# A change to a kernel

A Trainium2 kernel in raw Bass. Each change is traced through the code before it is run; then its result is given, and at the end why.

## The inputs

From the reference program:

~~~python
D_MODEL = 1024
BATCH = 1
SEQ = 256
DEPTH = 1
GRID_W = 64
CTX_LEN = 256
N_MIXERS = 2
N_HEADS = 16
HEAD_DIM = D_MODEL // N_HEADS
NA_MAX_ROWS = 8
NA_COLS = 16
POOL_SIZES = (2, 4, 8, 16)
N_POOL_GROUPS = len(POOL_SIZES)
POOL_GROUP_DIM = D_MODEL // N_POOL_GROUPS
N_EXPERTS = 32
TOP_K = 4
D_EXPERT = D_MODEL
SWIGLU_LIMIT = 7.0
SWIGLU_ALPHA = 1.702
RMS_EPS = 1e-6
N_ATTN_LAYERS = (DEPTH + N_MIXERS - 1) // N_MIXERS
N_POOL_LAYERS = DEPTH // N_MIXERS
kernel_name = 'hybrid_natten_pool_moe_dit'
_drawn_inputs = setup_inputs
def setup_inputs(seed: int = 0) -> dict:
    key = jax.random.key(seed)
    ks = jax.random.split(key, 20)
    f32 = jnp.float32
    D = D_MODEL
    nrm = lambda k, shape, s: jax.random.normal(k, shape, f32) * s
    return {
        'x': nrm(ks[0], (BATCH, SEQ, D), 1.0),
        'c': nrm(ks[1], (BATCH, D), 1.0),
        'ctx': nrm(ks[2], (BATCH, CTX_LEN, D), 1.0),
        'c_ctx': nrm(ks[3], (D,), 1.0),
        'ada_w': nrm(ks[4], (DEPTH, D, 6 * D), 0.5 * D ** -0.5),
        'ada_b': nrm(ks[5], (DEPTH, 6 * D), 0.02),
        'norm_g': 1.0 + nrm(ks[6], (DEPTH, 4, D), 0.05),
        'na_w_qkv': nrm(ks[7], (N_ATTN_LAYERS, D, 3 * D), D ** -0.5),
        'na_w_o': nrm(ks[8], (N_ATTN_LAYERS, D, D), D ** -0.5),
        'na_rpb': nrm(ks[9], (N_ATTN_LAYERS, N_HEADS, 2 * NA_MAX_ROWS - 1, 2 * NA_COLS - 1), 0.1),
        'pool_w': nrm(ks[10], (N_POOL_LAYERS, N_POOL_GROUPS, POOL_GROUP_DIM, POOL_GROUP_DIM), POOL_GROUP_DIM ** -0.5),
        'pool_b': nrm(ks[11], (N_POOL_LAYERS, N_POOL_GROUPS, POOL_GROUP_DIM), 0.02),
        'pool_scale': 1.0 + nrm(ks[12], (N_POOL_LAYERS, D), 0.1),
        'moe_w_router': nrm(ks[13], (DEPTH, D, N_EXPERTS), D ** -0.5),
        'moe_b_router': nrm(ks[14], (DEPTH, N_EXPERTS), 0.01),
        'moe_w_up': nrm(ks[15], (DEPTH, N_EXPERTS, D, 2 * D_EXPERT), D ** -0.5),
        'moe_b_up': nrm(ks[16], (DEPTH, N_EXPERTS, 2 * D_EXPERT), 0.02),
        'moe_w_down': nrm(ks[17], (DEPTH, N_EXPERTS, D_EXPERT, D), D_EXPERT ** -0.5),
        'moe_b_down': nrm(ks[18], (DEPTH, N_EXPERTS, D), 0.02),
    }
def setup_inputs(seed=0):
    import zlib
    import numpy as np
    out = dict(_drawn_inputs(seed))
    spreads = {}
    factors = {'na_rpb': 4.332, 'moe_b_up': 8.0, 'moe_b_down': 8.0, 'moe_b_router': 2.778}
    for name, (base, spread) in spreads.items():
        noise = np.random.default_rng([zlib.crc32(name.encode()), seed]).standard_normal(out[name].shape)
        drawn = base * np.exp(spread * noise) if base else spread * noise
        out[name] = __import__('jax').numpy.asarray(drawn.astype(out[name].dtype))
    for name, factor in factors.items():
        out[name] = (out[name] * factor).astype(out[name].dtype)
    return out
~~~

## The kernel

This version passes the check below. Parts that the changes do not touch are left out, as marked.

~~~python
from contextlib import ExitStack
import concourse.bass as bass
import numpy as np
from concourse import mybir
from concourse.alu_op_type import AluOpType as ALU
F32 = mybir.dt.float32
F32R = mybir.dt.float32r
BF16 = mybir.dt.bfloat16
I32 = mybir.dt.int32
ACT = mybir.ActivationFunctionType
AX = mybir.AxisListType
P = 128
D = 1024
TOK = 256
CTX = 256
KC = D // P
# ... lines 17 to 19 left out
E, TOPK = 32, 4
SLOTS = 64
TWICE = (6, 14, 22)
HALVES = (2, 4, 9, 11, 17, 19, 26, 28)
HALF_SLOTS = SLOTS // 2
SMALL_SHARE = TOK * TOPK * len(HALVES) // (E - 2)
MAX_EXTRA = SMALL_SHARE // (HALF_SLOTS + 1) + (TOK * TOPK - SMALL_SHARE) // (SLOTS + 1) + 1
# ... lines 27 to 35 left out
HALF = 512
# ... lines 37 to 51 left out
def build(nc, x, c, ctx_in, c_ctx, ada_w, ada_b, norm_g, w_qkv, w_o, rpb, w_router, b_router,
          w_up, b_up, w_down, b_down, out):
    with ExitStack() as st:
# ... lines 55 to 59 left out
        def sem(name):
            return st.enter_context(nc.semaphore(name))
        pair = [st.enter_context(nc.psum_tensor(f"pair{i}", [P, 2, HALF], F32)) for i in range(4)]
        bank = [pair[i // 2][:, i % 2, :] for i in range(8)]
# ... lines 64 to 66 left out
        tokens = sb("tokens", [P, 4, D])
        extra = sb("extra", [P, 3 * D])
# ... lines 69 to 81 left out
        h2 = q_mem[:, :].rearrange("p (t d) -> p t d", t=2)
        v_round = also("v_round", [P, 4 * D])
        v_mem = sb("v_mem", [P, 4 * D])
# ... lines 85 to 102 left out
        late_high = also("late_high", [P, 4 * D])
        late = sb("late", [P, 4 * D])
        for i in range(4):
            mod_high.append(also("mod_high", [P, D]) if i == 3 else late_high[:, D * i:D * i + D])
            mod.append(sb("mod", [P, D]) if i == 3 else late[:, D * i:D * i + D])
        gate1, shift2, scale2, gate2 = mod
        h_high = [m.rearrange("p (k t) -> p k t", k=2) for m in (mod_high[0], mod_high[1], mod_high[2], mod_high[3][:, :])]
        probs = [extra[:, 512 * i:512 * i + 512] for i in range(4)]
        mod_rows = [extra[:, 2048 + HALF * g:2048 + HALF * g + HALF] for g in range(2)]
        gain_high = late_high[:, 3 * D:4 * D]
        adab = sb("adab", [P, 2, HALF])
# ... lines 114 to 121 left out
        small = pT_mem[:, 0:12 * E].rearrange("p (i e) -> p i e", e=E)
        pick = pT_mem[:, 384:512].rearrange("p (t s) -> p t s", t=2)
# ... lines 124 to 127 left out
        ones = sb("ones", [P, P])
        before = sb("before", [P, P])
        pmod = sb("pmod", [P, 1])
        slot_no = sb("slot_no", [P, 2, SLOTS])
# ... lines 132 to 143 left out
        rstd = sb("rstd", [P, 8, 2])
# ... lines 145 to 150 left out
        xe = hT_mem[:, 0:HALF]
# ... lines 152 to 155 left out
        rank_e, gate_e2 = small[:, 6:8, :], small[:, 4:6, :]
# ... lines 157 to 165 left out
        bsel = tables[0:3 * E, 640:640 + SLOTS // 2].bitcast(BF16)
        gate_slot = sb("gate_slot", [P, 1])
        zeros = sb("zeros", [1, P + HALF], BF16)
# ... lines 169 to 192 left out
        consts = sem("consts")
        dve_step = sem("dve_step")
        adab_zero = sem("adab_zero")
        c_sig, c_silu, c_T, cond_ready = sem("c_sig"), sem("c_silu"), sem("c_T"), sem("cond_ready")
        rows_ready, bc_done = sem("rows_ready"), sem("bc_done")
        sums_done, v_zero, w_rounded = sem("sums_done"), sem("v_zero"), sem("w_rounded")
        ssq_ready, ms_ready, rstd_ready = sem("ssq_ready"), sem("ms_ready"), sem("rstd_ready")
        mod_ready, tr_done, tr_act = sem("mod_ready"), sem("tr_done"), sem("tr_act")
        proj_done, proj_act, proj_dve = sem("proj_done"), sem("proj_act"), sem("proj_dve")
        bias_ready, bias_used = sem("bias_ready"), sem("bias_used")
        s_done, max_ready, exp_ready = sem("s_done"), sem("max_ready"), sem("exp_ready")
        sum_inv, prob_ready, pT_done, pT_ready = sem("sum_inv"), sem("prob_ready"), sem("pT_done"), sem("pT_ready")
        o_done, o_ready = sem("o_done"), sem("o_ready")
        wo_done, x1_ready, h2_ready = sem("wo_done"), sem("x1_ready"), sem("h2_ready")
        in_rows, colsT_done, wr_ready, logit0_done, logit0_ready = sem("in_rows"), sem("colsT_done"), sem("wr_ready"), sem("logit0_done"), sem("logit0_ready")
        x1T_done, x1T_ready, logit_done = sem("x1T_done"), sem("x1T_ready"), sem("logit_done")
# ... lines 209 to 214 stand in the diff
        owner_ready, rT_done, rT_ready, tables_done = sem("owner_ready"), sem("rT_done"), sem("rT_ready"), sem("tables_done")
        tables_ready, rank_ready, bsel_ready, bup_split = sem("tables_ready"), sem("rank_ready"), sem("bsel_ready"), sem("bup_split")
        xe_ready, xeT_done = sem("xe_ready"), sem("xeT_done")
        pick_ready, comb_ready = sem("pick_ready"), sem("comb_ready")
        gather_done, xT_ready, combT_done, combT_ready = sem("gather_done"), sem("xT_ready"), sem("combT_done"), sem("combT_ready")
        glu_done, glu_ready, lin_ready = sem("glu_done"), sem("glu_ready"), sem("lin_ready")
        sig_ready, pre_ready, act_ready = sem("sig_ready"), sem("pre_ready"), sem("act_ready")
        aT_low, aT_high, aT_dve, aT_act = sem("aT_low"), sem("aT_high"), sem("aT_dve"), sem("aT_act")
        y_ready, y_split, slot_gates = sem("y_ready"), sem("y_split"), sem("slot_gates")
        lin_done, y_done = sem("lin_done"), sem("y_done")
        heavy_ready, heavy_counted, over_ready = sem("heavy_ready"), sem("heavy_counted"), sem("over_ready")
        part_done, acc_done = sem("part_done"), sem("acc_done")
        gated, fin_ready = sem("gated"), sem("fin_ready")
        def chunk_here(eng, n):
            twice = any(n % RING in chunks for chunks in ADA0_CHUNKS)
            eng.wait_ge(slot_in[n % RING], 16 * (n // RING + 1 + twice))
# ... lines 231 to 234 left out
        def tiles(b):
            rows = HALF_SLOTS if isinstance(b, int) and b < FIXED and PLACE_OF[b] in HALVES else SLOTS
            return P // rows, rows, D * rows // P
        def place_in_ring(q):
            return q - (q > OUTSIDE)
        def outside_columns(k, n):
            if k < 2:
                return hT_mem[:, 2048 + D * k + HALF * n:2048 + D * k + HALF * n + HALF]
            if k == 2:
                return bdown_mem[:, HALF * n:HALF * n + HALF]
            return hT_mem[:, HALF:2 * HALF] if n == 0 else v_mem[:, 3072:3584]
# ... lines 246 to 267 left out
        def step_columns(s):
            return slot_of(step_chunk(s)), slice(D * (s % 2), D * (s % 2) + D)
# ... lines 270 to 279 left out
        def two_rows(b):
            return by_row(q_mem[:, HALF * b:HALF * b + HALF])
# ... lines 282 to 287 left out
        def wpair(n, i):
            return ring[:, slot_of(n + i // 2), D * (i % 2):D * (i % 2) + D]
        def load_bias(eng, h):
            s = h % BIAS_SLOTS
            for half in range(2):
                first = (h * RPB_ROWS + 5 - half) * RPB_COLS + 15 - (GRID_W - 1)
                src = bass.AP(rpb.tensor, first, [[1, GRID_W], [RPB_COLS, BIAS_ROWS], [1, GRID_W]])
                dst = bias[64 * half:64 * half + 64, s, :]
# ... lines 296 to 308 left out
        def _(sp):
# ... lines 310 to 313 left out
            def source(n):
                if n in QQ:
                    return qkv_2k[QQ.index(n), :, :, 0:D]
                if n < VV:
                    return qkv_2k[n - KK, :, :, D:2 * D]
                if n < ADA1:
                    half, k4 = (n - VV) // 2, (n - VV) % 2
                    return qkv_4k[k4, :, :, 2 * D + HALF * half:2 * D + HALF * half + HALF]
# ... lines 322 to 326 left out
            def load_modulation(x, i):
                n = ADA0_CHUNKS[x][i]
                rows = ada_w[0].rearrange("(i k p) n -> i p k n", p=P, k=4)[i]
                for kind in range(2):
                    c0 = D * kind + TOK * x
# ... lines 332 to 370 left out
            def spread(g):
                sp.wait_ge(mod_rows_ready, g + 1)
                for j in range(4):
                    row = mod[2 * g + j // 2][:, HALF * (j % 2):HALF * (j % 2) + HALF]
# ... lines 375 to 380 left out
            def load_outside(pieces):
                rows = down_4k[0, 1].rearrange("p (k n) -> p k n", k=4)
                for k in pieces:
                    for n in range(1 if k < 3 else 2):
                        c = slice(HALF * n, HALF * n + HALF) if k == 3 else slice(0, D)
                        home = (hT_mem[:, 2048 + D * k:2048 + D * k + D] if k < 2 else bdown_mem if k == 2
# ... lines 387 to 405 left out
            load_chunk(0, 2, 0)
            spread(1)
            sp.wait_ge(s_done, DUOS)
            load_chunk(0, 3, 0)
            sp.wait_ge(bias_used, DUOS)
            load_chunk(0, 4, 0)
            for g in range(2):
                sp.wait_ge(in_mod[g], 256)
            sp.wait_ge(in_rows, 64)
            load_outside((2,))
            sp.wait_ge(bup_split, 1)
            sp.wait_ge(expert_in[0], 16)
            load_chunk(SECOND, 0, 1)
            for j in range(1, 3):
                sp.wait_ge(ring_free, ADA1 + 2 * j)
                sp.wait_ge(expert_in[j], 16)
# ... lines 422 to 428 stand in the diff
            sp.wait_ge(tables_ready, 1)
            for p in range(2, FIXED_PLACES):
                b = PLACE_OF.index(p)
                load_expert(sp.value_load(whose_i[0:1, b:b + 1], min_val=0, max_val=E - 1), p)
                if p == 2:
                    sp.wait_ge(outside_in, 5 * 16)
                    sp.wait_ge(ring_free, EXP + PER)
                    sp.dma_start(bdown, b_down[0]).then_inc(in_bdown, 16)
            last_block = number_of_blocks(sp)
            with sp.Fori(FIXED, last_block) as b:
                e = sp.value_load(whose_i[0:1, bass.ds(b, 1)], min_val=0, max_val=E - 1)
                for j in range(PER - 1):
                    sp.wait_ge(ring_free, b * PER + (EXP + PER * (FIXED_PLACES - FIXED - 1) + j + 1))
                    if j != UPS - 1:
                        load_chunk(e, j, FIXED_PLACES)
                        continue
                    for half, landed in enumerate((expert_in[j], last_up_in)):
                        n = slice(2 * D * half, 2 * D * half + 2 * D)
# ... lines 447 to 449 left out
                for half, landed in enumerate((expert_in[PER - 1], last_in)):
                    n = slice(2 * D * half, 2 * D * half + 2 * D)
                    rows = down_4k[bass.ds(e, 1), 1].rearrange("a p n -> (a p) n")
                    sp.dma_start(expert_chunk(FIXED_PLACES, PER - 1)[:, n], rows[:, n]).then_inc(landed, 16)
            for t in range(2):
                for i in range(2):
                    h = slice(HALF * i, HALF * i + HALF)
# ... lines 457 to 460 left out
        def _(pool):
            g = nc.gpsimd
            n = 0
            g.memset(ones[:, :], 1.0).then_inc(pool_step, 1)
# ... lines 465 to 467 left out
            g.iota(slot_no[:, :, :], [[0, 2], [1, SLOTS]], base=1, channel_multiplier=0,
# ... lines 469 to 480 left out
            g.affine_select(out=before[:, :], in_=ones[:, :], compare_op=ALU.is_gt, fill=0.0, base=0,
                            pattern=[[1, P]], channel_multiplier=-1).then_inc(consts, 1)
            def powers(k, cols):
                pool.wait_ge(ms_ready, k + 1)
                g.tensor_tensor(rstd[:, k, 0:cols], ms[:, k, 0:cols], neghalf[:, 0:1].to_broadcast([P, cols]),
                                ALU.pow).then_inc(rstd_ready, 1)
            pool.wait_ge(adab_zero, 1)
            b0 = ada_b[0][0:2 * D].rearrange("(s x j n) -> s j x n", s=2, x=4, j=2)
# ... lines 489 to 494 left out
            pool.wait_ge(rstd_ready, 1)
# ... lines 496 to 503 left out
            g.tensor_scalar(qcol[:, :], qcol[:, :], -float(WIN // 2), 0.0, ALU.add, ALU.max).then_inc(pool_step, 1)
            pool.wait_ge(pool_step, 6)
            g.tensor_scalar(qcol[:, :], qcol[:, :], float(GRID_W - WIN), 0.0, ALU.min, ALU.add).then_inc(pool_step, 1)
# ... lines 507 to 512 left out
            g.tensor_tensor(wmask[:, :], wtmp[:, 0, :], wtmp[:, 1, :], ALU.add).then_inc(pool_step, 1)
# ... lines 514 to 522 left out
            for g_, j, i in ((0, 0, 1), (0, 1, 1), (1, 0, 2), (1, 1, 2), (1, 2, 3), (1, 3, 3)):
                h = slice(HALF * (j % 2), HALF * (j % 2) + HALF)
                pool.dma_start(gain_rows[32 * j:32 * j + 32, g_, :],
                               norm_g[0][i:i + 1, h].to_broadcast([32, HALF])).then_inc(in_gain, 16)
            def mask_bias(h):
# ... lines 528 to 530 left out
                g.tensor_tensor(rows8, rows8, wmask[:, :].unsqueeze(1).to_broadcast([P, BIAS_ROWS, GRID_W]),
                                ALU.add).then_inc(bias_ready, 1)
# ... lines 533 to 546 left out
        def _(sc):
# ... lines 548 to 552 left out
            def squares(t):
                s.activation(kT_mem[:, D * t:D * t + D], tokens[:, t, :], ACT.Square,
# ... lines 555 to 580 left out
            s.activation(v_mem[:, :], ones[:, 0:1].to_broadcast([P, 4 * D]), ACT.Copy, scale=0.0).then_inc(v_zero, 1)
            sc.wait_ge(v_zero, 1)
            sc.dma_start(v_mem[0:1, :], ada_b[0][2 * D:6 * D].rearrange("(a n) -> a n", a=1)).then_inc(in_adab_rest, 16)
# ... lines 584 to 603 left out
            def take_projections(first):
                for i in range(first, first + (8 if first < 16 else 4), 2):
# ... lines 606 to 608 left out
                    else:
                        h = slice(HALF * ((i - 16) // 4), HALF * ((i - 16) // 4) + HALF)
# ... lines 611 to 643 left out
            def take_exp_gate(t):
                sc.wait_ge(exp_gate_in, t + 1)
                s.activation(small[:, 8 + t, :], small[:, t, :], ACT.Exp, bias=nmax[:, 0, t:t + 1]).then_inc(exp_gate, 1)
            def take_x1T(t, half):
                i = 2 * t + half
                sc.wait_ge(x1T_done, i + 1)
                s.activation(x1T[:, 4 * half:4 * half + 4, P * t:P * t + P], bank[i][:, :].rearrange("p (k t) -> p k t", k=4),
                             ACT.Copy).then_inc(x1T_ready, 1)
            def take_part_logit(t):
                sc.wait_ge(part_logit_done, t + 1)
                s.activation(part_logit[:, t, :], bank[4 + 2 * t][:, 0:P], ACT.Copy).then_inc(part_logit_ready, 1)
            sc.wait_ge(s_done, DUOS)
            sc.dma_start(x1, token_rows(x)).then_inc(in_res, 16)
            for t in range(2):
                if t == 1:
                    sc.wait_ge(ssq_ready, 7)
                for i in range(2):
                    if (t, i) != (1, 1):
                        sc.wait_ge(wo_done, 2 * t + i + 1)
                    else:
                        sc.wait_ge(ring_free, EXP)
                    s.activation(junk[:, HALF * i:HALF * i + HALF], bank[4 + 2 * t + i][:, :], ACT.Square,
                                 accum_out=ssq2[:, t, i:i + 1]).then_inc(ssq_ready, 1)
                if t == 1:
# ... lines 668 to 678 stand in the diff
            def take_xe(b):
                sc.wait_ge(gather_done, b + 1)
                s.activation(xe, bank[3][:, :], ACT.Copy).then_inc(xe_ready, 1)
            def take_xT(b):
                sc.wait_ge(xeT_done, b + 1)
                s.activation(xT, bank[3][:, :].rearrange("p (j s) -> p j s", j=4), ACT.Copy).then_inc(xT_ready, 1)
            take_xe(0)
            sc.wait_ge(gT_done, 1)
            s.activation(gT, bank[7][0:E, 0:TOK], ACT.Copy).then_inc(gT_ready, 1)
            take_xT(0)
            sc.wait_ge(rT_done, 1)
            s.activation(rT, bank[7][0:E, 0:TOK], ACT.Copy).then_inc(rT_ready, 1)
            def block_step(b, is_first=False, xT_first=True):
                sc.wait_ge(combT_done, b + 1)
                if not is_first:
                    sc.wait_ge(combT_ready, b)
# ... lines 695 to 726 left out
        def _(ve):
            d = nc.vector
            steps = [0]
            def step(ins):
                ins.then_inc(dve_step, 1)
                steps[0] += 1
                ve.wait_ge(dve_step, steps[0])
# ... lines 734 to 741 left out
            def make_turns():
# ... lines 743 to 747 left out
                while b <= FIXED:
# ... lines 749 to 752 left out
                    else:
                        while end <= FIXED and turns[PLACE_OF[end]] - end == turns[PLACE_OF[b]] - b:
                            end += 1
                        d.tensor_scalar(turn[:, b:end], block_no[:, b:end], float(turns[PLACE_OF[b]] - b), None, ALU.add)
                    b = end
                d.tensor_scalar(number[:, :], pmod[0:E, :], 1.0, None, ALU.add)
                d.tensor_scalar(last_one[:, :], pmod[0:E, :], float(SECOND), None, ALU.is_equal)
                step(d.tensor_scalar(middle[:, :], pmod[0:E, :], float(SECOND), None, ALU.is_lt))
                for p in TWICE:
                    b = PLACE_OF.index(p) + 1
                    d.memset(turn_rank[:, b:b + 1], -float(SLOTS))
                step(d.scalar_tensor_tensor(middle[:, :], pmod[0:E, :], 0.0, middle[:, :], ALU.is_gt, ALU.mult))
            make_turns()
            def mean_squares(k, src, cols):
                d.tensor_scalar(ms[:, k, 0:cols], src, 1.0 / D, EPS, ALU.mult, ALU.add).then_inc(ms_ready, 1)
# ... lines 768 to 770 left out
            def norm_tokens(part):
                ve.wait_ge(rstd_ready, part + 1)
                for t in range(2 * part, 2 * part + 2):
                    d.tensor_scalar(tokens[:, t, :], tokens[:, t, :], rstd[:, part, t % 2:t % 2 + 1], None,
                                    ALU.mult).then_inc(mod_ready, 1)
            def sum_rows(i):
# ... lines 777 to 780 left out
                if k == 0:
                    ve.wait_ge(in_adab_rest, 16)
                    at = 0 if n == ADA1 else 2 * D
                    so_far = v_mem[:, at:at + 2 * D]
# ... lines 785 to 787 left out
                d.scalar_tensor_tensor(wchunk(n), wchunk(n), condT[:, k, 0:1], so_far, ALU.mult, ALU.add).then_inc(sums_done, 1)
            def add_rows(x_):
                n = slice(P * x_, P * x_ + P)
                ve.wait_ge(ring_free, ADA0_FREED[x_])
                ve.wait_ge(in_adab, 64)
                d.tensor_tensor(adab[:, 0, n], bank[x_ % 2][:, n], adab[:, 0, n], ALU.add).then_inc(rows_ready, 1)
            def take_columns(x_):
                n = slice(P * x_, P * x_ + P)
# ... lines 796 to 800 left out
                for part in range(2):
                    d.scalar_tensor_tensor(scol[:, x_, :, part], cols[:, 2:4, part], 1.0, gains, ALU.add, ALU.mult).then_inc(cols_ready, 1)
                    d.tensor_copy(hcol[:, x_, :, part], cols[:, 0:2, part]).then_inc(cols_ready, 1)
                ve.wait_ge(cols_ready, 4 * x_ + 4)
            def modulate_even(part, chunks):
                for k in chunks:
                    h = hT[:, k, TOK * part:TOK * part + TOK]
                    d.tensor_scalar(h, h, scol[:, ada_row(k), ada_group(k), part:part + 1],
                                    hcol[:, ada_row(k), ada_group(k), part:part + 1], ALU.mult, ALU.add).then_inc(mod_dve, 1)
# ... lines 810 to 835 left out
            def take_projections(first):
                for i in range(first + 1, first + (8 if first < 16 else 4), 2):
# ... lines 838 to 840 left out
                    else:
                        h = slice(HALF * ((i - 16) // 4), HALF * ((i - 16) // 4) + HALF)
# ... lines 843 to 896 left out
            def make_mod_rows(g):
# ... lines 898 to 903 left out
                else:
                    ins = d.scalar_tensor_tensor(mod_rows[1], bank[7][:, :], one_more[:, 0:1], gain_rows[:, 1, :],
                                                 ALU.add, ALU.mult)
                ins.then_inc(mod_rows_ready, 1)
            def scores(m):
# ... lines 909 to 913 left out
                d.tensor_tensor(sl, sl, bias[:, b0:b0 + 2, 2 * GRID_W * (1 - t):2 * GRID_W * (1 - t) + 256], ALU.add).then_inc(bias_used, 1)
# ... lines 915 to 946 left out
            def scale_router():
# ... lines 948 to 952 left out
                d.tensor_scalar(ident4, slot_no[:, 0, 0:E], pmod[:, 0:1], 1.0, ALU.subtract, ALU.is_equal)
                d.tensor_reduce(wr_sum, wr_shift.rearrange("p k e -> p e k"), AX.X, ALU.add).then_inc(wr_ready, 1)
            ve.wait_ge(in_bup, 16)
            step(d.tensor_copy(bup_parts[0:E, :], bup))
            step(d.tensor_tensor(bup, bup, bup_parts[0:E, :], ALU.subtract))
            step(d.tensor_copy(bup_part, bup))
            step(d.tensor_tensor(bup, bup, bup_part, ALU.subtract))
            d.tensor_copy(bup_parts[E:2 * E, :], bup_part)
            d.tensor_copy(bup_parts[2 * E:3 * E, :], bup).then_inc(bup_split, 1)
            scale_router()
            logit, top, rest, gate_e, mask = (small[:, 2 * i:2 * i + 2, :] for i in (0, 1, 3, 4, 5))
            def choose(t):
                ve.wait_ge(logit_done, t + 1)
                ve.wait_ge(logit0_ready, 1)
                step(d.scalar_tensor_tensor(logit[:, t, :], bank[5 + 2 * t][:, 0:E], rstd[:, 3 + 2 * t, 0:1], logit0,
                                            ALU.mult, ALU.add))
                step(d.max(top[:, t, 0:8], logit[:, t, :]))
                d.tensor_scalar(nmax[:, 0, t:t + 1], top[:, t, 0:1], -1.0, None, ALU.mult).then_inc(exp_gate_in, 1)
# ... lines 971 to 976 stand in the diff
            for t in range(2):
                for i in range(2):
                    ve.wait_ge(ssq_ready, 5 + 3 * t + i)
                    h = slice(HALF * i, HALF * i + HALF)
                    d.tensor_tensor(tmp[:, t, h], bank[4 + 2 * t + i][:, :], gate1[:, h], ALU.mult).then_inc(mx_used, 1)
                step(d.tensor_tensor(ssq2[:, t, 0:1], ssq2[:, t, 0:1], ssq2[:, t, 1:2], ALU.add))
                mean_squares(2 + 2 * t, ssq2[:, t, 0:1], 1)
                ve.wait_ge(mx_used, 2 * t + 2)
                if t == 1:
                    ve.wait_ge(logit0_done, 1)
                    d.tensor_tensor(logit0, bank[3][:, 0:E], br[:, :], ALU.add).then_inc(logit0_ready, 1)
                ve.wait_ge(rstd_ready, 3 + 2 * t)
                d.scalar_tensor_tensor(x1[:, t, :], tmp[:, t, :], rstd[:, 2 + 2 * t, 0:1], x1[:, t, :],
                                       ALU.mult, ALU.add).then_inc(x1_ready, 1)
                if t == 1:
                    choose(0)
                ve.wait_ge(x1_ready, t + 1)
# ... lines 994 to 1007 stand in the diff
                ins.then_inc(pick_ready, 1)
            def make_comb(ranks, gates, b):
                for t in range(2):
                    ins = d.tensor_scalar(comb[:, t, :, :], slot_no[:, :, :], ranks[:, t, bass.ds(b, 1)],
                                          gates[:, t, bass.ds(b, 1)], ALU.is_equal, ALU.mult)
# ... lines 1013 to 1019 stand in the diff
                step(d.tensor_tensor(gate_e[:, t, :], gate_e[:, t, :], mask[:, t, :], ALU.mult))
                step(d.tensor_reduce(top[:, t, 10:11], gate_e[:, t, :], AX.X, ALU.add))
                step(d.reciprocal(top[:, t, 11:12], top[:, t, 10:11]))
                d.tensor_scalar(gate_e2[:, t, :], gate_e[:, t, :], top[:, t, 11:12], None, ALU.mult).then_inc(gates_ready, 1)
            ve.wait_ge(gates_ready, 2)
            ve.wait_ge(counts_done, 1)
            step(d.tensor_copy(count, bank[6][0:E, 0:1]))
            d.tensor_scalar(small_one, count, float(HALF_SLOTS), middle[:, 0:1], ALU.is_le, ALU.mult).then_inc(heavy_ready, 1)
            d.tensor_scalar(heavy, count, float(SLOTS), middle[:, 0:1], ALU.is_gt, ALU.mult).then_inc(heavy_ready, 1)
            make_comb(rank_e, gate_e2, 0)
            for i in range(3):
                ins = d.tensor_scalar(owner3[E * i:E * i + E, 0:1], pmod[E * i:E * i + E, 0:1], 0.0, None, ALU.is_equal)
            step(ins)
            make_bsel(0)
            ve.wait_ge(heavy_counted, 1)
            heavies_before, smalls_before, heavies, smalls = (bank[6][0:E, a:a + 1] for a in range(8, 12))
            step(d.tensor_scalar(middle_turn, heavies, number[:, 0:1], None, ALU.add))
# ... lines 1037 to 1040 left out
            d.scalar_tensor_tensor(small_lead, small_lead, float(E), middle_turn, ALU.add, ALU.subtract)
            step(d.scalar_tensor_tensor(heavy_lead, heavies_before, 2.0, middle_turn, ALU.add, ALU.subtract))
            step(d.scalar_tensor_tensor(chosen_turn, heavy_lead, heavy, middle_turn, ALU.mult, ALU.add))
            step(d.scalar_tensor_tensor(chosen_turn, small_lead, small_one, chosen_turn, ALU.mult, ALU.add))
            step(d.tensor_scalar(my_turn, chosen_turn, middle[:, 0:1], last_one[:, 0:1], ALU.mult, ALU.add))
# ... lines 1046 to 1048 left out
            step(d.scalar_tensor_tensor(done, twice, 1.0, at_half, ALU.add, ALU.add))
            step(d.scalar_tensor_tensor(left, done, -float(SLOTS), count, ALU.mult, ALU.add))
            step(d.tensor_scalar(more[:, 0:1], left, 0.0, None, ALU.is_gt))
            step(d.scalar_tensor_tensor(more[:, 1:2], left, float(SLOTS), more[:, 0:1], ALU.is_gt, ALU.add))
            step(d.scalar_tensor_tensor(more[:, 2:3], left, float(2 * SLOTS), more[:, 1:2], ALU.is_gt, ALU.add))
            d.scalar_tensor_tensor(over, left, float(3 * SLOTS), more[:, 2:3], ALU.is_gt, ALU.add).then_inc(over_ready, 1)
            step(d.tensor_scalar(owner_fixed, turn[:, :], my_turn, None, ALU.is_equal))
# ... lines 1056 to 1059 left out
            step(d.tensor_scalar(place, block_no[:, :], -float(FIXED + 1), first, ALU.add, ALU.subtract))
            step(d.tensor_scalar(inside, place, over, None, ALU.is_lt))
            step(d.scalar_tensor_tensor(owner_over, place, 0.0, inside, ALU.is_ge, ALU.mult))
            step(d.scalar_tensor_tensor(base_over, place, done, owner_over, ALU.add, ALU.mult))
            d.tensor_tensor(owner, owner_fixed, owner_over, ALU.add)
            step(d.scalar_tensor_tensor(base, base_over, -float(SLOTS), base_fixed, ALU.mult, ALU.add))
# ... lines 1066 to 1071 left out
            d.tensor_scalar(total_i[:, :], bank[6][0:1, 128:129], float(FIXED + 1), None, ALU.add)
# ... lines 1073 to 1076 left out
            def add_part(t, b, is_first=False, banks=(6, 7)):
                ve.wait_ge(part_done, b * 4 + (2 * t + 2))
                for n in range(2):
                    dst = acc[:, t, HALF * n:HALF * n + HALF]
                    if is_first:
                        d.tensor_copy(dst, bank[banks[n]][:, :]).then_inc(acc_done, 1 + (4 if (t, n) == (0, 0) else 0))
                    else:
                        d.tensor_tensor(dst, dst, bank[banks[n]][:, :], ALU.add).then_inc(acc_done, 1)
            def block_step(b, is_first=False, is_second=False):
                ve.wait_ge(gather_done, b + 1)
                make_pick(rank_col, b + 1)
# ... lines 1088 to 1103 left out
                d.scalar_tensor_tensor(act, lin, 1.0, glu, ALU.add, ALU.mult).then_inc(act_ready, 1)
# ... lines 1105 to 1126 left out
            def finish(t):
                ve.wait_ge(gated, t + 1)
                ve.wait_ge(rstd_ready, 7 + t)
                for i in range(2):
                    h = slice(HALF * i, HALF * i + HALF)
                    d.scalar_tensor_tensor(tmp[:, t, h], tmp[:, t, h], rstd[:, 6 + t, 0:1], x1[:, t, h],
                                           ALU.mult, ALU.add).then_inc(fin_ready, 1)
# ... lines 1134 to 1141 left out
        def _(pe):
            mm, tr = nc.tensor.matmul, nc.tensor.transpose
            def idle_products(dst, count):
                for _ in range(count):
                    mm(dst[:, 0:P], ident[:, :], ident[:, :], start=True, stop=True)
            pe.wait_ge(consts, 9)
            idle_products(bank[3], 10)
# ... lines 1149 to 1161 left out
            def ada_block(x_, halves=range(2)):
                for i in halves:
                    n = ADA0_CHUNKS[x_][i]
                    chunk_here(pe, n)
                    for k in range(4 * i, 4 * i + 4):
                        for j in range(4):
                            c0 = D * (j // 2) + TOK * (k % 4) + P * (j % 2)
                            last = mm(bank[x_ % 2][32 * j:32 * j + 32, P * x_:P * x_ + P], condT[:, k, :],
                                      wchunk(n)[:, c0:c0 + P], start=k == 0, stop=k == KC - 1)
                    last.then_inc(ring_free, 1)
            def turn_columns(x_):
                pe.wait_ge(rows_ready, x_ + 1)
                n = slice(P * x_, P * x_ + P)
                tr(bank[2 + x_ % 2][:, n], adab[:, 0, n], ident[:, :]).then_inc(rowsT_done, 1)
            def sum_partitions(n):
                for j in range(4):
                    last = mm(bank[7][32 * j:32 * j + 32, :], ones[:, 0:32], wchunk(n)[:, HALF * j:HALF * j + HALF],
# ... lines 1179 to 1187 left out
            idle_products(bank[3], 10)
# ... lines 1189 to 1199 left out
            def query_step(k, tiles=range(KC)):
                parts = parts_of(k)
                if k == 0:
                    pe.wait_ge(tr_act, 4)
                    for b in range(KC // 2):
                        mm(q_bank(b), zeros[:, 0:P], zeros[:, P:P + HALF], start=True, stop=False)
                for i in tiles:
                    for part, (w, h) in parts:
                        last = mm(q_bank(i // 2)[:, TOK * (i % 2):TOK * (i % 2) + TOK], w[:, P * i:P * i + P], h[:, 0:TOK],
# ... lines 1209 to 1213 left out
                    if k == KC - 1 and i % 2 == 1:
                        mm(q_bank(i // 2), zeros[:, 0:P], zeros[:, P:P + HALF], start=False, stop=True).then_inc(proj_done, 1)
# ... lines 1216 to 1234 left out
            for s in range(KC, 2 * KC):
                k = s % KC
                parts = parts_of(s)
                for i in range(8):
# ... lines 1239 to 1241 left out
                    for part, (w, h) in parts:
                        last = mm(bank[i][:, :], w[:, P * i:P * i + P], h,
# ... lines 1244 to 1250 left out
            def value_step(s):
                half, k2 = (s - 2 * KC) // 4, (s - 2 * KC) % 4
# ... lines 1253 to 1255 left out
                for k in (2 * k2, 2 * k2 + 1):
                    c = slice(HALF * (k % 2), HALF * (k % 2) + HALF)
                    for t in range(4):
                        i = 4 * half + t
                        if k == 0:
                            pe.wait_ge(proj_act if i % 2 == 0 else proj_dve, 2 + i // 2 + 1)
                        tok = slice(P * t, P * t + P)
                        h_up, h_low = h_high[k // 2][:, k % 2, tok], hT_low[:, k, tok]
                        for part, (w, h) in enumerate(((w_low, h_up), (w_up, h_up), (w_up, h_low))):
                            last = mm(bank[i][:, :], h, w[:, c], start=k == 0 and part == 0, stop=k == KC - 1 and part == 2)
# ... lines 1266 to 1271 left out
            def score(m):
# ... lines 1273 to 1275 left out
                for j in range(2):
                    p0 = HD * j
                    last = mm(pair[m % 2][:, j, :], qT[p0:p0 + HD, p, P * t:P * t + P], kT[p0:p0 + HD, p, :],
# ... lines 1279 to 1288 left out
            def mix(m):
# ... lines 1290 to 1293 left out
                for kc in range(4):
                    for j in range(2):
                        h = 2 * p + j
                        last = mm(bank[6][HD * j:HD * j + HD, P * t:P * t + P], v[:, kc, HD * h:HD * h + HD],
# ... lines 1298 to 1328 left out
            pe.wait_ge(mod_rows_ready, 2)
            for t in range(2):
                for i in range(2):
                    for k in range(KC):
                        if t == 0 and i == 0 and k % 2 == 0:
                            chunk_here(pe, WO + k // 2)
                        if t == 1 and i == 1 and k == 0:
                            pe.wait_ge(wr_ready, 1)
                        last = mm(bank[4 + 2 * t + i][:, :], oT[:, k, P * t:P * t + P],
                                  wpair(WO, k)[:, HALF * i:HALF * i + HALF], start=k == 0, stop=k == KC - 1)
                        if t == 1 and i == 1 and k % 2 == 1:
                            last.then_inc(ring_free, 1)
                    if (t, i) != (1, 1):
                        last.then_inc(wo_done, 1)
                    if (t, i) == (0, 1):
                        pe.wait_ge(in_rows, 64)
# ... lines 1345 to 1350 stand in the diff
                pe.wait_ge(x1_ready, t + 1)
                if t == 1:
                    pe.wait_ge(logit0_ready, 1)
                for i in range(2 * t, 2 * t + 2):
                    for j in range(4):
                        k = 4 * (i % 2) + j
                        last = tr(bank[i][:, P * j:P * j + P], x1[:, t, P * k:P * k + P], ident[:, :])
                    last.then_inc(x1T_done, 1)
                pe.wait_ge(mx_used, 2 * t + 2)
                if t == 1:
                    idle_products(bank[4], 2)
                for half in range(2):
                    pe.wait_ge(x1T_ready, 2 * t + half + 1)
                    for j in range(4):
                        k = 4 * half + j
# ... lines 1366 to 1382 stand in the diff
                for t in range(2):
                    for n in range(parts):
                        last = mm(bank[3][rows * n:rows * n + rows, 0:cols], pick[:, t, 0:rows], h2[:, t, cols * n:cols * n + cols],
                                  start=t == 0, stop=t == 1)
                        if (t, n) == (0, 0) and frees:
                            last.then_inc(ring_free, 1)
                last.then_inc(gather_done, 1)
            def transpose_xe(b):
                pe.wait_ge(xe_ready, b + 1)
                for j in range(KC // tiles(b)[0]):
# ... lines 1393 to 1399 stand in the diff
            pe.wait_ge(gates_ready, 2)
            for t in range(2):
                last = tr(bank[7][0:E, P * t:P * t + P], gate_e2[:, t, :], ident[:, :])
            last.then_inc(gT_done, 1)
            transpose_xe(0)
            pe.wait_ge(rank_ready, 1)
            pe.wait_ge(gT_ready, 1)
            for t in range(2):
                last = tr(bank[7][0:E, P * t:P * t + P], rank_e[:, t, :], ident[:, :])
            last.then_inc(rT_done, 1)
            pe.wait_ge(heavy_ready, 2)
            mm(bank[6][0:E, 8:10], before[0:E, 0:E], classes, start=True, stop=True)
            mm(bank[6][0:E, 10:12], ones[0:E, 0:E], classes, start=True, stop=True).then_inc(heavy_counted, 1)
            def count_extra():
                pe.wait_ge(over_ready, 1)
                mm(bank[6][0:E, 12:13], before[0:E, 0:E], over, start=True, stop=True).then_inc(first_done, 1)
            def make_tables():
                pe.wait_ge(owner_ready, 1)
                pe.wait_ge(rT_ready, 1)
                mm(bank[6][0:1, 64:64 + NCOL], pmod[0:E, 0:1], owner, start=True, stop=True)
                mm(bank[6][0:1, 128:129], over, ones[0:E, 0:1], start=True, stop=True)
                for t in range(2):
                    mm(bank[5][:, NCOL * t:NCOL * t + NCOL], rT[:, P * t:P * t + P], owner, start=True, stop=False)
                    mm(bank[5][:, NCOL * t:NCOL * t + NCOL], ones[0:E, :], base, start=False, stop=True)
                for t in range(2):
                    last = mm(bank[5][:, NCOL * (2 + t):NCOL * (3 + t)], gT[:, P * t:P * t + P], owner, start=True, stop=True)
                last.then_inc(tables_done, 1)
            def carry(t, banks):
                for n in range(2):
                    mm(bank[banks[n]][:, :], ident[:, :], acc[:, t, HALF * n:HALF * n + HALF], start=True, stop=False)
            def combine(t, b, banks=(6, 7), carried=False):
# ... lines 1431 to 1436 left out
                if has_biases:
                    pe.wait_ge(in_bdown, 16)
                    for n in range(2):
                        mm(bank[banks[n]][:, :], gT[:, P * t:P * t + P], bdown[:, HALF * n:HALF * n + HALF],
                           start=True, stop=False)
                opened = has_biases or carried
                for part in (y_high, y_low):
                    for n in range(2):
                        last = mm(bank[banks[n]][:, :], combT[64 * n:64 * n + 64, t, :], part[64 * n:64 * n + 64, :],
# ... lines 1446 to 1448 left out
            def nothing(start):
                return mm(bank[2][:, :], zeros[:, 0:P], zeros[:, P:P + HALF], start=start, stop=not start)
            def block_step(b, p, is_first=False, is_again=False, is_last=True):
                parts, rows, cols = tiles(b)
                def up_out(half, n):
                    out_ = bank[half][rows * n:rows * n + rows, 0:cols]
                    return out_ if parts == 2 else out_.rearrange("p (c j) -> p c j", j=2)
                def up_columns(w, half, n):
                    c0 = D * half + HALF * (n if parts == 2 else n // 2)
                    if parts == 2:
                        return w[:, c0:c0 + HALF]
                    return w[:, c0:c0 + HALF].rearrange("p (c u j) -> p u c j", u=2, j=2)[:, n % 2, :, :]
                def up(half, k):
                    w = expert_chunk(p, k // 2)[:, 2 * D * (k % 2):2 * D * (k % 2) + 2 * D]
                    per = KC // parts
                    r0 = rows * (k // per)
                    for n in range(parts):
                        last = mm(up_out(half, n), xT[:, k % per, r0:r0 + rows], up_columns(w, half, n),
                                  start=is_first and k == 0, stop=k == KC - 1)
                    return last
                def add_bias(half):
                    for n in range(parts):
                        ins = mm(up_out(half, n), bsel[:, 0:rows], up_columns(bup_parts, half, n),
                                 start=not is_first, stop=False)
                        if (half, n) == (0, 0) and not (is_first or is_again):
# ... lines 1474 to 1510 left out
                for t in range(2):
# ... lines 1512 to 1514 left out
                    for n in range(parts):
                        last = mm(bank[4][rows * n:rows * n + rows, P * t:P * t + P], comb[:, t, 0, 0:rows], ident[:, :],
# ... lines 1517 to 1527 left out
                gather(b + 1, frees=is_last)
                pe.wait_ge(act_ready, b + 1)
                for j in range(2):
                    last = tr(bank[5][:, P * j:P * j + P], act[:, j:HALF:4] if parts == 2 else act[:, j:2 * P:2], ident[:, :])
# ... lines 1532 to 1534 left out
                if parts == 2:
                    pe.wait_ge(slot_gates, b + 1)
                    for j in range(2):
                        last = tr(bank[4][:, P * j:P * j + P], act[:, 2 + j:HALF:4], ident[:, :])
# ... lines 1539 to 1545 left out
                for k in range(KC):
                    half, j = k // 4, k % 4
                    if j == 0:
                        chunk_arrived(UPS + half)
                    if k == KC - 2 and not is_fixed(b):
                        pe.wait_ge(last_in, b * 16 + 16 * (1 - FIXED))
                    outside = is_first and UPS + half == OUTSIDE
                    w = None if outside else expert_chunk(p, UPS + half)[:, D * j:D * j + D]
                    per = KC // parts
                    r0 = rows * (k // per)
                    for n in range(parts):
                        c0 = cols * n % HALF
                        last = mm(bank[2][rows * n:rows * n + rows, c0:c0 + cols], aT[:, k % per, r0:r0 + rows],
# ... lines 1559 to 1584 left out
def kernel(**inputs):
# ... lines 1586 to 1593 left out
    args.append(nc.dram_tensor("out_x", (1, TOK, D), F32, kind="ExternalOutput").ap())
# ... lines 1595 to 1597 left out
~~~

## The check

Each version is built for the chip and then run in the instruction-level simulator with its race detector on. The run must end, and the outputs must be finite and agree with the reference within bounds. A version can fail by a data race, a semaphore race, a deadlock, NaN or inf, wrong values, a read of memory that it has not written, or a refusal by the build. The simulator fills memory that was never written with NaN and refuses most reads of bytes that still belong to an earlier tile.

## Change 1, to the kernel above

~~~diff
--- before.py
+++ after.py
@@ -209,6 +209,7 @@
         part_logit_done, part_logit_ready = sem("part_logit_done"), sem("part_logit_ready")
         mx_used = sem("mx_used")
         exp_gate_in, exp_gate = sem("exp_gate_in"), sem("exp_gate")
+        rank0_done, pick0_ready = sem("rank0_done"), sem("pick0_ready")
         mask_ready, gates_ready, rank_done = sem("mask_ready"), sem("gates_ready"), sem("rank_done")
         gT_done, gT_ready = sem("gT_done"), sem("gT_ready")
         counts_done, blocks_ready, first_done = sem("counts_done"), sem("blocks_ready"), sem("first_done")
@@ -422,7 +423,7 @@
                 load_chunk(SECOND, j, 1)
             sp.wait_ge(part_logit_done, 2)
             load_outside((0, 1, 3))
-            sp.wait_ge(h2_ready, 2)
+            sp.wait_ge(h2_ready, 3)
             sp.wait_ge(expert_in[3], 16)
             load_chunk(SECOND, 3, 1)
             load_expert(SECOND, 1, range(4, PER))
@@ -668,11 +669,11 @@
                     for half in range(2):
                         take_x1T(0, half)
                     take_part_logit(0)
+                    for half in range(2):
+                        take_x1T(1, half)
                 sc.wait_ge(x1_ready, t + 1)
                 sc.wait_ge(ssq_ready, 6 + 3 * t)
                 s.activation(junk, x1[:, t, :], ACT.Square, accum_out=ssq3[:, t:t + 1]).then_inc(ssq_ready, 1)
-            for half in range(2):
-                take_x1T(1, half)
             take_part_logit(1)
             take_exp_gate(0)
             take_exp_gate(1)
@@ -971,6 +972,9 @@
                 step(d.memset(top[:, t, TOPK:8], NOT_A_LOGIT))
                 step(d.match_replace(rest[:, t, :], top[:, t, 0:8], logit[:, t, :], NOT_A_LOGIT))
                 d.tensor_tensor(mask[:, t, :], rest[:, t, :], logit[:, t, :], ALU.not_equal).then_inc(mask_ready, 1)
+            def finish_rows(t, h):
+                d.scalar_tensor_tensor(h2[:, t, h], h2[:, t, h], rstd[:, 3 + 2 * t, 0:1], shift2[:, h],
+                                       ALU.mult, ALU.add).then_inc(h2_ready, 1)
             ve.wait_ge(in_res, 16)
             ve.wait_ge(in_mod[0], 256)
             ve.wait_ge(in_mod[1], 256)
@@ -994,14 +998,24 @@
                 step(d.tensor_tensor(h2[:, t, :], x1[:, t, :], scale2[:, :], ALU.mult))
                 ve.wait_ge(ssq_ready, 7 + 3 * t)
                 mean_squares(3 + 2 * t, ssq3[:, t:t + 1], 1)
-                ve.wait_ge(rstd_ready, 4 + 2 * t)
-                d.scalar_tensor_tensor(h2[:, t, :], h2[:, t, :], rstd[:, 3 + 2 * t, 0:1], shift2[:, :],
-                                       ALU.mult, ALU.add).then_inc(h2_ready, 1)
+                if t == 0:
+                    ve.wait_ge(rstd_ready, 4)
+                    finish_rows(0, slice(0, D))
+            def rank_tokens(t):
+                return d.scalar_tensor_tensor(rank_e[:, t, :], bank[0][:, E * t:E * t + E], 1.0, mask[:, t, :], ALU.add, ALU.mult)
+            def pick_first(t):
+                return d.tensor_scalar(pick[:, t, :], slot_no[:, 0, :], rank_e[:, t, 0:1], None, ALU.is_equal)
+            ve.wait_ge(rank0_done, 1)
+            step(rank_tokens(0))
+            pick_first(0).then_inc(pick0_ready, 1)
+            ve.wait_ge(rstd_ready, 6)
             choose(1)
+            finish_rows(1, slice(0, HALF))
             ve.wait_ge(rank_done, 1)
-            d.scalar_tensor_tensor(rank_e, bank[0][:, 0:2 * E].rearrange("p (t e) -> p t e", t=2), 1.0, mask, ALU.add,
-                                   ALU.mult).then_inc(rank_ready, 1)
+            rank_tokens(1).then_inc(rank_ready, 1)
             ve.wait_ge(rank_ready, 1)
+            pick_first(1).then_inc(pick_ready, 1)
+            finish_rows(1, slice(HALF, D))
             def make_pick(ranks, b):
                 for t in range(2):
                     ins = d.tensor_scalar(pick[:, t, :], slot_no[:, 0, :], ranks[:, t, bass.ds(b, 1)], None, ALU.is_equal)
@@ -1013,7 +1027,6 @@
                 ins.then_inc(comb_ready, 1)
             def make_bsel(b):
                 d.tensor_copy(bsel, owner3[:, bass.ds(b, 1)].to_broadcast([3 * E, SLOTS])).then_inc(bsel_ready, 1)
-            make_pick(rank_e, 0)
             for t in range(2):
                 ve.wait_ge(mask_ready, t + 1)
                 ve.wait_ge(exp_gate, t + 1)
@@ -1345,6 +1358,7 @@
                         tr(bank[7][:, 0:2 * KC], ada_rows[:, :], ident[0:2 * KC, 0:2 * KC]).then_inc(colsT_done, 1)
             pe.wait_ge(wr_ready, 2)
             mm(bank[3][:, 0:E], ones[:, :], wr_sum, start=True, stop=True).then_inc(logit0_done, 1)
+            mask = small[:, 10:12, :]
             for t in range(2):
                 if t == 1:
                     idle_products(bank[4], 2)
@@ -1366,17 +1380,26 @@
                         last = mm(bank[4 + 2 * t][32 * j:32 * j + 32, 0:P], wr2[:, k, :], x1T[:, k, P * t:P * t + P],
                                   start=half == 0, stop=half == 1)
                 last.then_inc(part_logit_done, 1)
+                if t == 1:
+                    pe.wait_ge(mask_ready, 1)
+                    mm(bank[0][:, 0:E], before[:, :], mask[:, 0, :], start=True, stop=True).then_inc(rank0_done, 1)
+                    mm(bank[0][:, E:2 * E], ones[:, :], mask[:, 0, :], start=True, stop=False)
                 pe.wait_ge(part_logit_ready, t + 1)
                 mm(bank[5 + 2 * t][:, 0:E], part_logit[:, t, :], ident4, start=True, stop=True).then_inc(logit_done, 1)
-            mask = small[:, 10:12, :]
-            pe.wait_ge(mask_ready, 1)
-            mm(bank[0][:, 0:E], before[:, :], mask[:, 0, :], start=True, stop=True)
-            mm(bank[0][:, E:2 * E], ones[:, :], mask[:, 0, :], start=True, stop=False)
-            idle_products(bank[4], 6)
+            def gather_first(t):
+                for n in range(2):
+                    pe.wait_ge(h2_ready, 1 if t == 0 else 2 + n)
+                    last = mm(bank[3][SLOTS * n:SLOTS * n + SLOTS, :], pick[:, t, :], h2[:, t, HALF * n:HALF * n + HALF],
+                              start=t == 0, stop=t == 1)
+                if t == 1:
+                    last.then_inc(gather_done, 1)
+            pe.wait_ge(pick0_ready, 1)
+            gather_first(0)
             pe.wait_ge(mask_ready, 2)
             mm(bank[0][:, E:2 * E], before[:, :], mask[:, 1, :], start=False, stop=True).then_inc(rank_done, 1)
             idle_products(bank[4], 3)
-            pe.wait_ge(h2_ready, 2)
+            pe.wait_ge(pick_ready, 1)
+            gather_first(1)
             def gather(b, frees=False):
                 parts, rows, cols = tiles(b)
                 pe.wait_ge(pick_ready, b + 1)
@@ -1393,7 +1416,6 @@
                     c0 = 2 * P * (j // 2) + j % 2
                     last = tr(bank[3][:, P * j:P * j + P], xe[:, c0:c0 + 2 * P - 1:2], ident[:, :])
                 last.then_inc(xeT_done, 1)
-            gather(0)
             for t in range(2):
                 last = mm(bank[6][0:E, 0:1], mask[:, t, :], ones[:, 0:1], start=t == 0, stop=t == 1)
             last.then_inc(counts_done, 1)
~~~

### Trace

1. The hunks in order.
- Two new semaphores, `rank0_done` and `pick0_ready`.
- SP: the `h2_ready` wait goes from 2 to 3.
- ACT: `take_x1T(1, half)` (banks 2 and 3, `x1T`) moves ahead of the Square of `x1[:, 1]`.
- DVE: `finish_rows` is factored out (`h2`, `rstd`, `shift2`, `h2_ready`).
- DVE: rank and pick are split per tile (bank 0, `rank_e`, `mask`, `pick`). The tile 1 rows finish in two halves.
- DVE: `make_pick(rank_e, 0)` is removed.
- PE: `mask` is named earlier.
- PE: the two tile 0 rank matmuls into bank 0 move ahead of the tile 1 logit matmul. `gather_first` writes bank 3. Six idle products go.
- PE: `gather(0)` is removed.

2. Semaphore counts. `h2_ready` gets 1 from `finish_rows(0, slice(0, D))`, 2 from the low half of tile 1 and 3 from the high half. SP waits for 3, which is the final value. `gather_first` waits for 1, 1, 2, 3, and `n = 0` reads `h2[:, 1, 0:512]`, the half that raises the count to 2. `pick_ready` gets 1 from `pick_first(1)`, replacing the one from `make_pick(rank_e, 0)`, so block b still raises it to b + 2. `gather_done` gets 1 from `gather_first(1)`. The totals match those of the old code.

3. Does the ACT move deadlock? At t = 1 ACT now runs `take_x1T(0, ·)`, `take_part_logit(0)`, `take_x1T(1, 0)`, `take_x1T(1, 1)`, and then the Square. `take_x1T(1, ·)` waits for `x1T_done` 3 and 4. PE gives those after `x1_ready` 2 and `logit0_ready` 1. DVE gives `x1_ready` 2 after `ssq_ready` 9 and `rstd_ready` 5. Counting `ssq_ready`: 4 at the start, 5 and 6 from the tile 0 banks, 7 from `x1[:, 0]`, 8 and 9 from the tile 1 banks, 10 from `x1[:, 1]`. Value 9 comes before the moved copies, so PE is not waiting on the delayed Square. Only DVE's wait for 10 is later.

4. Does the new PE and DVE chain close a cycle? PE waits for `mask_ready` 1, which `choose(0)` gives after `logit_done` 1, from PE's t = 0 trip. DVE waits for `rank0_done` after `ssq_ready` 10. That Square precedes `take_part_logit(1)` on ACT and needs nothing from DVE beyond `x1_ready` 2. `choose(1)` needs `logit_done` 2, which PE issues before `pe.wait_ge(pick0_ready, 1)`. `pick0_ready` comes before `choose(1)`. `mask_ready` 2 comes from `choose(1)`, then `rank_done`, then `pick_ready` 1, then `h2_ready` 3. Each wait has a producer that does not depend on it, so the chain runs to its end.

5. Bank 0 against ACT. The moved matmuls overwrite columns 0:64 of bank 0, which `take_x1T(0, 0)` reads. PE passed `pe.wait_ge(x1T_ready, 1)` in its t = 0 trip, and that increment sits on the copy itself. ACT's read is complete.

6. Bank 0 against DVE, the new pair. PE issues:
`mm(bank[0][:, 0:E], before, mask[:, 0, :], start=True, stop=True).then_inc(rank0_done, 1)`
`mm(bank[0][:, E:2 * E], ones, mask[:, 0, :], start=True, stop=False)`
The increment is on the first matmul. The second carries none. DVE runs `ve.wait_ge(rank0_done, 1)` and then `rank_tokens(0)`, which reads `bank[0][:, 0:32]` on all 128 partitions. The second matmul writes `bank[0][:, 32:64]` on all 128 partitions: the same bank and all four quadrants.

Does anything else order that write with the read? DVE's earlier waits, `ssq_ready` 10, `logit_done` 1 and `logit0_done` 1 among them, are all produced without reference to the second matmul. `logit_done` 2 does follow it on PE, but DVE waits for that in `choose(1)`, after `rank_tokens(0)`. In the other direction, PE has no wait between the two matmuls, and its first wait on DVE's progress, `pick0_ready`, comes later. So neither access is ordered before the other.

Do the disjoint columns save it? The Trainium skill, "PSUM — Partial Sum Buffer", states that two engines in one bank and quadrant at once collide even at disjoint columns, and that PSUM has to be guarded by bank and quadrant, not by address. The old code read bank 0 only after `rank_done`, which sat on the last of the three matmuls. The new read of columns 0:32 and the write of columns 32:64 form an unordered bank conflict.

7. Accumulation in bank 0. The second `start=True` clears the written-bits of the bank but leaves the data in 0:32, whose group is closed. No other `start=True` reaches bank 0 before `mm(bank[0][:, E:2 * E], before, mask[:, 1, :], start=False)`: the logit matmul goes to bank 7, the gather to bank 3. That third matmul follows `pick0_ready`, which follows `step(rank_tokens(0))`, so it is ordered after DVE's first read. `rank_tokens(1)` waits for `rank_done`. The sums are right.

8. Bank 3. Its earlier readers are `take_x1T(1, 1)`, covered by PE's `x1T_ready` 4, and the `logit0` add, covered by `logit0_ready` 1. `gather_first(0)` opens partitions 0:64 and 64:128 with `start=True`, in separate quadrants, so neither clears the other's bits. Between the two calls PE writes banks 0 and 4 only. Output `[64, 512]` from `pick[:, t, :]` `[128, 64]` and `h2` `[128, 512]` fits one bank. `tiles(0)` depends on `PLACE_OF`, whose lines are left out; ACT's `take_xe` reads all 512 columns after `gather_done` 1.

9. Same-engine reads on DVE. `pick_first(0)` reads `rank_e[:, 0, 0:1]` after `step`. `pick_first(1)` follows `ve.wait_ge(rank_ready, 1)`. `rank_tokens(0)` reads `mask[:, 0]`, whose write raised `mask_ready` 1, which PE awaited before `rank0_done`; tile 1 is covered likewise through `mask_ready` 2 and `rank_done`. `rank_e` is `small[:, 6:8]`, the bytes of `rest`. `rank_tokens(0)` overwrites row 6, last read by the `not_equal` that raises `mask_ready` 1, so the overwrite is ordered. `choose(1)` uses row 7. `finish_rows(1, ·)` reads `h2[:, 1]`, written under `step`, and `rstd[:, 5]` after `rstd_ready` 6.

10. `pick` and the removed waits. `pick` is `pT_mem[:, 384:512]`, clear of `small` at 0:384, and each tile is written before its semaphore. `gather(0)` took its `pick_ready` 1 wait along, and it is restored before `gather_first(1)`; `frees` was False. `make_pick(rank_col, 1)` waits for `gather_done` 1 before overwriting. `rank_tokens` has one PSUM input, which is legal.

11. Weighing. Counts, shapes, accumulation and the wait chain all hold. The one fault is in step 6: DVE's read of bank 0 has no ordering with the second tile 0 matmul into the same bank and quadrants, and that lack of order exists on every schedule. A detector that compares only bytes would not flag it, and the outputs would then be right. The forecast is a PSUM bank conflict reported as a data race at `rank_tokens(0)`.

Verdict before the run: it fails with a data race (chance of passing: 25 in 100).

### Result

The version failed with a data race.

~~~text
PsumBankConflict: PSUM bank conflict (core 0): DVE READ(pair0) and the earlier PE WRITE(pair0) both use PSUM bank 0, partitions 0-31, and nothing orders them: the earlier instruction is PE instruction #1139 and engine DVE is only synchronized with PE instructions through #1138.
Prior Instruction I-4454 :  PE Matmult out=[dt.float32@pair0_set+32:[[1024, 128], [1, 32]]] in=[dt.float32@pT_mem_set+320:[[1024, 128], [1, 32]], dt.float32@ones_set:[[128, 128], [1, 128]]] start_tensor_calc=True stop_tensor_calc=False tile_size=(128, 128) tile_position=(0, 0) 
Current Instruction I-2866 : DVE TensorScalarPtr wait:S[rank0_done]>=1 out=[dt.float32@pT_mem_set+192:[[1024, 128], [1, 32]]] in=[dt.float32@pair0_set:[[1024, 128], [1, 32]], 1, dt.float32@pT_mem_set+320:[[1024, 128], [1, 32]]] op0=AluOpType.add reverse0=False op1=AluOpType.mult reverse1=False apply_transpose=False is_tensor_scalar_addr=False is_scalar_tensor_tensor=True is_tensor_tensor_scan=False negate_second_output=False  update:S[dve_step]++1
~~~

## Trying a fix

Step 6 found it: PE #1139, writing pair0+32 (columns 32:64 of bank 0), is the unmarked `ones` product; `rank0_done` sits on #1138, so `rank_tokens(0)`, reading pair0 columns 0:32, is synchronized only that far. The increment belongs on the second product.

~~~diff
--- before.py
+++ after.py
@@ -1383,6 +1383,6 @@
                 if t == 1:
                     pe.wait_ge(mask_ready, 1)
-                    mm(bank[0][:, 0:E], before[:, :], mask[:, 0, :], start=True, stop=True).then_inc(rank0_done, 1)
-                    mm(bank[0][:, E:2 * E], ones[:, :], mask[:, 0, :], start=True, stop=False)
+                    mm(bank[0][:, 0:E], before[:, :], mask[:, 0, :], start=True, stop=True)
+                    mm(bank[0][:, E:2 * E], ones[:, :], mask[:, 0, :], start=True, stop=False).then_inc(rank0_done, 1)
                 pe.wait_ge(part_logit_ready, t + 1)
                 mm(bank[5 + 2 * t][:, 0:E], part_logit[:, t, :], ident4, start=True, stop=True).then_inc(logit_done, 1)
~~~

The wait for `rank0_done` now covers both products, and the third product into bank 0 still follows `pick0_ready`, so the first read is ordered on both sides. The count stays 1 and no wait moves, so no new deadlock arises. The read falls while the second group is open, but its own columns are closed. The remaining risk is a conflict hidden behind this one, perhaps in left-out lines. Chance of passing: 87 in 100.

The patched version passed the check.

The run confirms that both products are now ordered before DVE's read; the patched version was not run on a chip. The patch cures the fault and keeps each hunk of the change. It gives up the overlap of `rank_tokens(0)` with the `ones` product in the same bank, which the rule forbids. The forecast's worry about left-out lines did not come true. No hunk was tested alone.

## Why change 1 failed

The rule is in the Trainium skill, "PSUM — Partial Sum Buffer": two engines in one bank and quadrant must be ordered even at disjoint columns.

Before the change DVE read the ranks in bank 0 only after `rank_done`, on the third matmul, and the Trainium skill, "TensorE: Matmul & The Clock Gate", states that matmuls complete in program order. That one wait therefore covered the two earlier products.

A chip would be harmed whenever the two accesses overlap in time: by the PSUM page, error status 1004 and usually some wrong data in the read (not run).

The trace in hindsight. The forecast was right, and step 6 decided it. Step 2 is false in "The totals match those of the old code": that holds for `pick_ready` and `gather_done`, but `h2_ready` ends at 3 against 2 before. Step 3's "4 at the start" for `ssq_ready` rests on left-out lines, though it agrees with the printed waits 5, 6, 7, 8, 9, 10. Step 8 left `tiles(0)` open for the same reason. The result settles step 11's doubt: the detector compares banks, not only bytes. The patched version keeps every other line of the change, bank 0 included, so the simulator found no fault in what steps 3 to 5 and 7 to 10 cleared.

To carry over. When a PSUM read is moved earlier onto a new semaphore, list every matmul into that bank issued after the one carrying the increment, and any access to it by the remaining engine. Each must be ordered with the read or go to another bank or quadrant, since disjoint columns do not separate them.
